# A change to a kernel

A Trainium2 kernel in Tile. Each change is traced through the code before it is run; then its result is given, and at the end why.

## The inputs

From the reference program:

~~~python
D_MODEL = 1024
BATCH = 1
SEQ = 1024
DEPTH = 2
PLE_DIM = 256
N_EVEN = (DEPTH + 1) // 2
N_ODD = DEPTH // 2
A_WIDTH = D_MODEL // 2
A_GROUPS = 4
A_GROUP_DIM = A_WIDTH // A_GROUPS
A_CHUNK = 128
B_HEADS = 4
B_HEAD_DIM = (D_MODEL // 2) // B_HEADS
B_WIDTH = B_HEADS * B_HEAD_DIM
B_CONV = 4
B_CHUNK = 64
C_HEADS = 8
C_HEAD_DIM = D_MODEL // (2 * C_HEADS)
C_VALUE_DIM = 2 * C_HEAD_DIM
Q_BLOCK = 128
D_FF = 4 * D_MODEL
EVEN_IN = 2 * A_WIDTH + 4 * B_WIDTH + 2 * B_HEADS
NORM_EPS = 1e-6
RES_SCALE = 0.5
kernel_name = 'hybrid_gmlp_gdn_diffattn_trunk'
_drawn_inputs = setup_inputs
def setup_inputs(seed: int = 0) -> dict:
    key = jax.random.key(seed)
    ks = jax.random.split(key, 32)
    f32 = jnp.float32
    def normal(k, shape, scale):
        return jax.random.normal(k, shape, f32) * scale
    def gain(k, shape):
        return 1.0 + 0.1 * jax.random.normal(k, shape, f32)
    dt = jnp.exp(jax.random.uniform(ks[9], (N_EVEN, B_HEADS), f32,
                                    minval=math.log(1e-3), maxval=math.log(1e-1)))
    return {
        'x': normal(ks[0], (BATCH, SEQ, D_MODEL), 1.0),
        'p': normal(ks[1], (DEPTH, BATCH, SEQ, PLE_DIM), 1.0),
        'ln_mix_e': gain(ks[2], (N_EVEN, D_MODEL)),
        'w_in_e': normal(ks[3], (N_EVEN, D_MODEL, EVEN_IN), D_MODEL ** -0.5),
        'gmlp_v_gain': gain(ks[4], (N_EVEN, A_WIDTH)),
        'gmlp_ws': normal(ks[5], (N_EVEN, A_GROUPS, A_CHUNK, A_CHUNK), A_CHUNK ** -0.5),
        'gmlp_bs': gain(ks[6], (N_EVEN, A_GROUPS, A_CHUNK)),
        'gdn_conv': normal(ks[7], (N_EVEN, B_CONV, 3 * B_WIDTH), B_CONV ** -0.5),
        'gdn_a_log': jnp.log(jax.random.uniform(ks[8], (N_EVEN, B_HEADS), f32, minval=1.0, maxval=16.0)),
        'gdn_dt_bias': dt + jnp.log(-jnp.expm1(-dt)),
        'gdn_out_gain': gain(ks[10], (N_EVEN, B_HEAD_DIM)),
        'w_out_e': normal(ks[11], (N_EVEN, A_WIDTH + B_WIDTH, D_MODEL), (A_WIDTH + B_WIDTH) ** -0.5 * RES_SCALE),
        'ln_mix_o': gain(ks[12], (N_ODD, D_MODEL)),
        'w_qkv_o': normal(ks[13], (N_ODD, D_MODEL, 3 * C_HEADS * C_VALUE_DIM), D_MODEL ** -0.5),
        'attn_q_gain': gain(ks[14], (N_ODD, C_HEAD_DIM)),
        'attn_k_gain': gain(ks[15], (N_ODD, C_HEAD_DIM)),
        'diff_lambda': normal(ks[16], (N_ODD, 4, C_HEAD_DIM), 0.1),
        'attn_sub_gain': gain(ks[17], (N_ODD, C_VALUE_DIM)),
        'w_out_o': normal(ks[18], (N_ODD, C_HEADS * C_VALUE_DIM, D_MODEL), (C_HEADS * C_VALUE_DIM) ** -0.5 * RES_SCALE),
        'ln_mlp': gain(ks[19], (DEPTH, D_MODEL)),
        'w_mlp1': normal(ks[20], (DEPTH, D_MODEL, D_FF), D_MODEL ** -0.5),
        'w_mlp2': normal(ks[21], (DEPTH, D_FF, D_MODEL), D_FF ** -0.5 * RES_SCALE),
        'ln_ple': gain(ks[22], (DEPTH, D_MODEL)),
        'w_ple_gate': normal(ks[23], (DEPTH, D_MODEL, D_MODEL), D_MODEL ** -0.5),
        'w_ple_proj': normal(ks[24], (DEPTH, PLE_DIM, D_MODEL), PLE_DIM ** -0.5 * RES_SCALE),
    }
def setup_inputs(seed=0):
    import zlib
    import numpy as np
    out = dict(_drawn_inputs(seed))
    spreads = {}
    factors = {'gmlp_v_gain': 3.496,
     'attn_q_gain': 3.067,
     'attn_k_gain': 3.262,
     'ln_ple': 5.002,
     'diff_lambda': 3.143}
    for name, (base, spread) in spreads.items():
        noise = np.random.default_rng([zlib.crc32(name.encode()), seed]).standard_normal(out[name].shape)
        drawn = base * np.exp(spread * noise) if base else spread * noise
        out[name] = __import__('jax').numpy.asarray(drawn.astype(out[name].dtype))
    for name, factor in factors.items():
        out[name] = (out[name] * factor).astype(out[name].dtype)
    return out
~~~

## The kernel

This version passes the check below. Parts that the changes do not touch are left out, as marked.

~~~python
import contextlib
import functools
import itertools
import math
from contextlib import ExitStack
import concourse.bass as bass
import concourse.tile as tile
from concourse import mybir
from concourse.masks import make_identity
F32 = mybir.dt.float32
F32R = mybir.dt.float32r
AF = mybir.ActivationFunctionType
# ... lines 13 to 16 left out
P = 128
D = 1024
S = 1024
KT = D // P
NT = S // P
# ... lines 22 to 25 left out
AHEAD = 7
WB = 12
EARLY = 3000
LAG = 3
# ... lines 30 to 40 stand in the diff
class Ordered:
    def __init__(self, tc):
        self.tc, self.engine = tc, tc.nc.tensor
        self.fill = False
        self.start(0)
    def start(self, lag):
        self.lag, self.last, self.before = lag, None, [None] * lag
        self.floor = None
    def slot(self):
        self.before.append(self.last)
# ... lines 51 to 66 left out
class Weight:
    def __init__(self, T, srcs, nk, m, lo_engine=None, per=2, raws=None):
        self.T, self.srcs, self.nk, self.m, self.per, self.raws = T, srcs, nk, m, per, raws or []
        self.lo_engine = lo_engine or T.nc.vector
        self.tiles = []
        self.pieces = -(-nk // per)
    def split(self, upto=None):
        while len(self.tiles) < min(upto or self.pieces, self.pieces):
            if len(self.raws) == len(self.tiles):
                self.load()
            self.tiles.append(self.T.parts(self.raws[len(self.tiles)], self.lo_engine))
    def load(self):
        ks = slice(len(self.raws) * self.per, min(self.nk, (len(self.raws) + 1) * self.per))
        raw = self.T.raw(ks.stop - ks.start, self.m)
        for ap, c in self.srcs:
            self.T.nc.sync.dma_start(raw[:, :, c : c + ap.shape[1]], ap.rearrange("(k p) m -> p k m", p=P)[:, ks])
        self.raws.append(raw)
    def at(self, k, cols=slice(None)):
        return [x[:, k % self.per, cols] for x in self.tiles[k // self.per]]
class Proj:
    def __init__(self, label, srcs, m, units, n, lo_engine=None):
        self.label, self.srcs, self.m, self.units, self.n, self.lo_engine = label, srcs, m, units, n, lo_engine
class Trunk:
    def __init__(self, tc, ctx):
        self.tc, self.nc = tc, tc.nc
        nc = self.nc
        self.cp = ctx.enter_context(tc.tile_pool(name="const", bufs=1))
        self.wp = ctx.enter_context(tc.tile_pool(name="w", bufs=2))
        self.hp = ctx.enter_context(tc.tile_pool(name="hs", bufs=1))
        ctx.enter_context(tc.tile_pool(name="gap", bufs=1)).tile([P, 8], F32, name="gap")
        self.tp = ctx.enter_context(tc.tile_pool(name="tmp", bufs=TB))
        self.sp = ctx.enter_context(tc.tile_pool(name="small", bufs=2))
# ... lines 99 to 101 left out
        self.dp = ctx.enter_context(tc.tile_pool(name="dram", bufs=1, space=DRAM))
# ... lines 103 to 114 left out
    def nm(self, s):
        self.n += 1
        return f"{s}_{self.n}"
    def tmp(self, cols=HT):
        t = self.tp.tile([P, HT], F32, tag="t", name=self.nm("t"))
        return t if cols == HT else t[:, :cols]
    def slot(self, tag, shape, dt=F32, name="s"):
        return self.rp.tile(shape, dt, tag=tag, name=self.nm(name))
    def aux(self, shape, tag, name):
        return self.ps.tile(shape, F32, tag=tag, name=self.nm(name))
    def mm_ps(self):
        self.turn += 1
        return self.aux([P, HT], self.wide[self.turn % len(self.wide)], "mm")
    def aux_ps(self):
        return self.aux([P, HT], "aux", "aux")
    def raw(self, n, m):
        return self.wp.tile([P, n, m], F32, tag="raw", name=self.nm("raw"), bufs=RB)
    def parts(self, raw, lo_engine):
        hi, lo = (self.wp.tile(list(raw.shape), F32R, tag="w", name=self.nm("w"), bufs=WB) for _ in range(2))
# ... lines 134 to 140 left out
    def stream(self, projs, first=None):
# ... lines 142 to 160 left out
    def mm3(self, ps, a, b, first, last, more=False):
# ... lines 162 to 171 left out
    def split(self, src, hi, lo, lo_engine=None):
        inst = self.nc.scalar.copy(hi, src)
        mark = self.casts.pop(0) if self.casts else None
        if mark:
            self.pe.behind(inst, mark)
        inst = (lo_engine or self.nc.vector).tensor_tensor(lo, src, f32(hi), ALU.subtract)
        if self.first_lo:
            self.pe.behind(inst, self.first_lo)
            self.first_lo = None
        self.split_mark = inst.ins.name
        return hi, lo
# ... lines 183 to 223 left out
    def mlp(self, x, x_tags, gain, w1, w2, gain_next, h_dram, p, last):
# ... lines 225 to 298 left out
        def sums(c):
            s1 = self.slot("B", [P, 2, 2, 256], F32, "s1")
            s1 = [s1[:, i] for i in range(2)]
# ... lines 302 to 335 left out
        def rest(c):
            u, g11 = us.pop(c), g11s.pop(c)
            g12, g21, g22, v, g2 = work()
            s1, s2, s3, a22 = sums(c)
# ... lines 340 to 368 left out
        def chained(c):
            u, g11, x = us.pop(c), g11s.pop(c), xs.pop(c)
            g12, g21, g22, v, g2 = work()
            s1, s2, s3, a22 = sums(c)
# ... lines 373 to 404 left out
        t3, t2, make_t4, make_t1 = operands()
# ... lines 406 to 422 left out
        keep = {}
# ... lines 424 to 429 left out
        def left(n, kt):
# ... lines 431 to 435 left out
            if n == 5:
                s1 = keep[1, kt] = load2(kept(0, kt), 1, 0, kt)
# ... lines 438 to 440 left out
            if n == 3:
                s4 = load2(raw(), 0, 1, kt)
                tt(s4, s4, keep[0, kt], ALU.add)
                return tt(s4, s4, keep[1, kt], ALU.subtract)
            if n == 7:
                s3 = load2(raw(), 1, 0, kt)
# ... lines 447 to 464 left out
        def add(m0, h, ps, done=lambda m, h: None):
# ... lines 466 to 568 left out
    def ple_out(self, pT, acc, gain, wg, wpj, out):
# ... lines 570 to 574 left out
        R = range(4)
# ... lines 576 to 597 left out
        def weight_p(l):
            ws = []
# ... lines 600 to 615 left out
        def projected(i, q, wp, cols=slice(0, HT)):
# ... lines 617 to 627 left out
        def gate(i, q, ps, plus, cols=slice(0, HT)):
# ... lines 629 to 634 left out
        def put(i, l, q, y, pp, pt, cols=slice(0, HT)):
# ... lines 636 to 645 left out
        u.append(self.sp.tile([P, HT], F32, tag="sqs0", name=self.nm("u"), bufs=1))
# ... lines 647 to 650 left out
        u.append(self.sp.tile([P, HT], F32, tag="sqs1", name=self.nm("u"), bufs=1))
        nc.scalar.copy(u[3], pss[3])
        t2 = [self.slot(f"c{8 + k}", [P, HT], F32, "t2") for k in R]
# ... lines 654 to 664 left out
        s1, s2 = ([self.hp.tile([P, HT], F32, tag=f"{n}1{k}", name=self.nm("s")) for k in R] for n in ("hi", "lo"))
# ... lines 666 to 673 left out
        for q in R:
            ps = product(q, a22, t4s)
            w.append(self.slot(f"c{8 + q}", [P, HT], F32, "w"))
            nc.scalar.copy(w[q], ps)
# ... lines 678 to 680 left out
        def make_s3(k):
            z = self.tmp()
            nc.scalar.activation(z, acc[k][1], AF.Copy, scale=gain[:, k : k + 1])
# ... lines 684 to 689 left out
        s1s = left(0, 0, lambda k: s1[k])
# ... lines 691 to 699 left out
        s4s = left(0, 4, lambda k: scaled(s2[k], 4 + k, 0, s2[k], ALU.add))
# ... lines 701 to 703 left out
        for q in R:
            pss.append(product(q, s1s, t1s))
# ... lines 706 to 710 left out
        halves = slice(0, 256), slice(256, HT)
        ys = [gate(0, 3, pss[3], u[3], cols) for cols in halves]
        self.pe.floor = self.pe.mark
        pt = transposed(0, 1, 3)
        for y, cols in zip(ys, halves):
            put(0, 1, 3, y, projected(0, 3, wp, cols), pt, cols)
        self.pe.floor = None
    def idle(self, n):
        for _ in range(n):
            self.pe.matmul(self.unread, lhsT=self.ident, rhs=self.ident, start=True, stop=True)
    def load_x(self, rows, half, gain, h_dram):
# ... lines 722 to 724 left out
        def keep(k, ps):
            xt = self.slot(f"c{k % 4}", [P, HT], F32, "xt")
            (nc.vector.tensor_copy if k % 4 else nc.scalar.copy)(xt, ps)
            nc.sync.dma_start(h_dram[k, :, half * HT : (half + 1) * HT], xt)
# ... lines 729 to 733 left out
        late, his = [], []
        def turn(k, ps, ts):
            for t in ts:
                self.pe.transpose(ps[:, t * P : (t + 1) * P], rows[t][:, k * P : (k + 1) * P], self.ident)
        def bank(k):
            return self.aux([P, HT], "aux" if half else BANKS[k % 4], "aux")
        early = []
        if not half:
            early = [bank(0), bank(1)]
            for ts, n in ((range(2), WAIT[0]), (range(2, 4), WAIT[1])):
                for k in range(2):
                    turn(k, early[k], ts)
# ... lines 746 to 748 left out
        for k in range(KT):
            if early:
                ps = early.pop(0)
            else:
                if not half and k > 3:
                    keep(*late.pop(0))
# ... lines 755 to 757 left out
            self.put_h(k, half, ps, gain[:, k : k + 1])
            his.append(self.hi_mark)
            if not half and k in (1, 3, 5):
                self.casts.append(self.hi_mark)
            late.append((k, ps))
            if half:
                keep(*late.pop())
# ... lines 765 to 770 stand in the diff
            ms = self.sp.tile([P, 4], F32, tag="ms", name=self.nm("ms"))
            nc.vector.tensor_tensor(ms, ss[:, 0], ss[:, 1], ALU.add)
            nc.vector.tensor_scalar(ms, ms, 1.0 / D, EPS, ALU.mult, ALU.add)
            self.take_hs(half, ms)
        while late:
            keep(*late.pop(0))
# ... lines 777 to 801 left out
    def attention(self, w_qkv, w_out, gain_next, h_dram):
# ... lines 803 to 816 left out
        def tok(t):
            return t // 4, slice((t % 4) * P, (t % 4 + 1) * P)
        def proj(label, srcs, t2s, evac):
            def units(w):
                for t2 in t2s:
                    ps = self.mm_ps()
                    for i in range(2):
                        h, c = tok(2 * t2 + i)
                        for k in range(KT):
                            self.mm3(ps[:, 256 * i : 256 * (i + 1)], [x[:, c] for x in hs[h][k]], w.at(k), k == 0, k == KT - 1)
                            if k == 3 or (k == 7 and i == 0):
                                yield None
                    yield evac(t2, ps)
            n = 256 // len(srcs)
            return Proj(label, [(ap, i * n) for i, ap in enumerate(srcs)], 256, units, 4 * len(t2s), nc.gpsimd)
        def proj_qk(hd, qk):
            def evac(t2, ps):
                if not qk:
                    qk.append([self.slot(f"c{2 * (hd % 2) + i}", [P, 4, P], F32, "q") for i in range(2)])
                    qk.append([self.slot(f"c{4 + i}", [P, 4, P], F32, "k") for i in range(2)])
# ... lines 837 to 851 left out
        def proj_v(pr, hf, out):
            def evac(t2, ps):
                if len(out) == pr:
                    out.append(self.slot(f"A{pr % 2}", [P, NT, 256], F32, "v"))
# ... lines 856 to 859 left out
        half = (slice(0, 64), slice(64, P))
        qlow = [self.slot(t, [P, 2, 2 * P], F32R, "ql") for t in ("c13", "d0")]
# ... lines 862 to 895 left out
        class Block:
# ... lines 897 to 906 left out
            def logits(me, r):
# ... lines 908 to 917 left out
                for c in range(nch):
                    k0, k1 = c * HT, min(n, (c + 1) * HT)
# ... lines 920 to 932 left out
            def transpose(me):
                me.aT = []
                for c in range((me.n + HT - 1) // HT):
                    k0, k1 = 4 * c, min(me.b + 1, 4 * c + 4)
# ... lines 937 to 941 left out
            def value(me):
# ... lines 943 to 955 left out
                bs = slice(4 * hf, 4 * hf + 4)
# ... lines 957 to 996 left out
        for _ in range(24):
# ... lines 998 to 1001 left out
        def pump():
            i = state[0] = state[0] + 1
            for (i0, u0), (i1, u1) in zip(marks, marks[1:]):
                if i0 < i <= i1:
                    want = u0 + (u1 - u0) * (i - i0) / (i1 - i0)
                    while state[1] < want:
                        next(fill)
                        state[1] += 1
            if i > TAIL:
                next(tail, None)
        def tails():
            puts = put_halves()
            for hf in range(2):
# ... lines 1015 to 1019 left out
                yield from self.mix_part(hf, KA[hf], w_out, h_dram)
            yield from puts
        tail = tails()
        blocks = []
        for g in range(8 * NB + 2):
            if g < 8 * NB:
                hd, b = divmod(g, NB)
                blocks.append(Block(hd, b))
# ... lines 1028 to 1030 left out
            pump()
# ... lines 1032 to 1035 left out
            pump()
# ... lines 1037 to 1040 left out
            pump()
            if g > 1:
                blocks[g - 2].value()
            pump()
# ... lines 1045 to 1049 left out
        for _ in tail:
            pass
        put_o(7, 0, os[7][0])
        put_o(7, 1, os[7][1])
    def mix_part(self, h, n, w_out, h_dram):
        nc = self.nc
        cols = slice(h * HT, (h + 1) * HT)
        for m in range(KT):
            if m % 2 == 0:
                w = self.weight(w_out[0 : n * P, m * P : (m + 2) * P], n, 256)
            res = self.tmp()
            nc.sync.dma_start(res, h_dram[m, :, cols])
            ps = self.mm_ps()
            for k in range(n):
                self.mm3(ps, w.at(k, slice((m % 2) * P, (m % 2 + 1) * P)), self.mixed[h][k], k == 0, k == n - 1)
# ... lines 1065 to 1067 left out
            nc.sync.dma_start(h_dram[m, :, cols], res)
    def mix_out(self, h, acc, w_out, h_dram, gain_next, k0=0, late=0):
        nc = self.nc
        cols = slice(h * HT, (h + 1) * HT)
        n = KT - k0
# ... lines 1073 to 1075 left out
        if late:
            order[: 2 * n] = sorted(order[: 2 * n], key=lambda o: (o[1] >= n - late, o))
        for m, i in order:
            ml = m % (wide // P)
            if i == 0:
                if ml == 0:
                    w = self.weight(w_out[k0 * P :, m * P : m * P + wide], n, wide, per=512 // wide)
                a = place[m] = acc(m)
                nc.sync.dma_start(a, h_dram[m, :, cols])
                pss[m] = self.mm_ps()
            a, ps = place[m], pss[m]
            k = (i + late) % n
            if h == 1 and k0 and (m, i) == (5, 0):
                self.pe.floor = self.rb_mark
            self.mm3(ps, w.at(k, slice(ml * P, (ml + 1) * P)), self.mixed[h][k0 + k], i == 0, i == n - 1)
# ... lines 1091 to 1096 left out
            nc.sync.dma_start(h_dram[m, :, cols], a)
            yield
        self.sqs_last = self.sqs[h]
        if h == 0:
# ... lines 1101 to 1103 left out
            for m in range(KT):
                a = acc(m)
                inst = nc.vector.scalar_tensor_tensor(a, a, gain_next[:, m : m + 1], self.rb[0], ALU.mult, ALU.mult)
# ... lines 1107 to 1109 left out
                nc.scalar.copy(hi, a)
                lows.append(nc.vector.tensor_tensor(lo, a, f32(hi), ALU.subtract).ins.name)
        yield
# ... lines 1113 to 1119 stand in the diff
        HD = 128
        mk = self.cp.tile([P, 192], F32, name="mk")
        eye, nm1, lm = mk[:, 0:32], mk[:, 32:64], mk[:, 64:192].rearrange("p (l j) -> p l j", j=32)
        carved = [self.slot(f"c{12 + i}", [P, 512], F32, "carved") for i in range(2)]
        used = [0, 0]
        def carve(shape, i=1):
# ... lines 1126 to 1128 left out
            assert used[i] <= 512
# ... lines 1130 to 1140 left out
        aux = self.aux
# ... lines 1142 to 1167 left out
        def gates():
# ... lines 1169 to 1179 left out
            pg = aux([P, 3, NC * G], "aux", "pg")
# ... lines 1181 to 1186 left out
            nc.scalar.copy(hi, pg[:, 0])
            for k in range(2):
                nc.scalar.copy(parts[:, k, 0], f32(hi))
                nc.vector.tensor_tensor(parts[:, k, 1], pg[:, 0], f32(hi), ALU.subtract)
            pt = aux([P, P], "aux", "pgt")
            self.pe.transpose(pt, parts.rearrange("p k q x -> p (k q x)"), self.ident)
            nc.scalar.copy(own[64:P], pt[64:P])
# ... lines 1194 to 1197 left out
        def spatial_weights():
            wsr = self.tmp().rearrange("p (g t) -> p g t", g=G)
            nc.sync.dma_start(wsr, ws.rearrange("g t s -> t g s"))
            pt = aux([P, G, P], "aux", "pws")
# ... lines 1202 to 1206 left out
        def proj_qkv(i, j, hfs):
            def units(w):
                for hf in hfs:
                    if (i, hf) not in qkv:
                        qkv[i, hf] = self.slot(f"A{i + 3 * hf}", [P, G, HT], F32, "qkv")
# ... lines 1212 to 1220 stand in the diff
                        for k in range(0 if first else KT):
                            self.mm3(ps, w.at(k, slice(ml * P, (ml + 1) * P)), hs[hf][k], k == 0, k == KT - 1)
                            if k < KT - 1:
                                yield None
                        cx = self.slot(f"c{10 + m % 2}", [P, 3 + HT], F32, "cx")
                        if hf:
                            nc.vector.tensor_copy(cx[:, 0:3], tails[:, m])
                        else:
                            nc.vector.memset(cx[:, 0:3], 0.0)
                        nc.vector.tensor_tensor(cx[:, 3:], ps, rb[hf], ALU.mult)
                        if not hf:
                            nc.vector.tensor_copy(tails[:, m], cx[:, HT : HT + 3])
                        y = self.tmp()
                        nc.scalar.activation(y, cx[:, 3:], AF.Copy, scale=conv[:, 3, m : m + 1])
                        for tap in range(3):
                            nc.vector.scalar_tensor_tensor(y, cx[:, tap : tap + HT], conv[:, tap, m : m + 1], y, ALU.mult, ALU.add)
                        th = self.tmp()
                        nc.scalar.activation(th, y, AF.Tanh, scale=0.5)
                        nc.vector.scalar_tensor_tensor(qkv[i, hf][:, m % 4], th, 1.0, y, ALU.add, ALU.mult)
                        made.add((i, hf, m % 4))
                        yield None
            c0 = 1024 + i * 512 + j * 256
            return Proj("qkv", [(w_in[:, c0 : c0 + 256], 0)], 256, units, 16 * len(hfs), qkv_lo)
        def proj_tok(label, w, t2, done):
            wide = w.m > 256
            ps = [] if wide else [self.mm_ps()]
            for i in range(2):
                t = 2 * t2 + i
                c = slice((t % 4) * P, (t % 4 + 1) * P)
                if wide:
                    ps.append(self.mm_ps())
# ... lines 1252 to 1256 left out
            yield done(ps if wide else [ps[0][:, 0:256], ps[0][:, 256:512]])
        def proj_z(j):
            def units(w):
                for t2 in range(4):
                    def done(ps):
                        z = self.tmp() if j else self.slot(f"c{2 + t2 % 2}", [P, HT], F32, "z")
                        for i in range(2):
                            if j == 0:
                                nc.vector.tensor_scalar(ba[:, 2 * t2 + i], ps[i][:, 256:264], rt(2 * t2 + i), None, ALU.mult)
                            nc.scalar.activation(z[:, i * 256 : (i + 1) * 256], ps[i][:, 0:256], AF.Copy, scale=rt(2 * t2 + i))
                        th = self.tmp() if j else self.slot(f"c{4 + t2 % 2}", [P, HT], F32, "z")
                        nc.scalar.activation(th, z, AF.Tanh, scale=0.5)
                        nc.vector.scalar_tensor_tensor(z, th, 1.0, z, ALU.add, ALU.mult)
                        nc.gpsimd.tensor_tensor(z.rearrange("p (a d) -> p a d", d=HD), z.rearrange("p (a d) -> p a d", d=HD), bc(og, 4, 1), ALU.mult)
                        nc.sync.dma_start(z_dram[2 * t2 : 2 * t2 + 2, :, j * 256 : (j + 1) * 256].rearrange("t p f -> p t f"), z.rearrange("p (t f) -> p t f", t=2))
                    yield from proj_tok("z", w, t2, done)
                made.add(f"z{j}")
            srcs = [(w_in[:, 2560 + j * 256 : 2816 + j * 256], 0)] + ([(w_in[:, 3072:3080], 256)] if j == 0 else [])
            return Proj("z", srcs, 264 if j == 0 else 256, units, 32, z_lo)
        uv_dram = self.dp.tile([2, NT, P, 512], F32, name="uv_dram")
        def beside(main, side, every, start=0):
            for n, x in enumerate(main):
                if n >= start and n % every == 0:
                    next(side, None)
                yield x
        def proj_uv(col, j):
            def units(w):
                for t2 in range(4):
                    def done(ps):
                        if (col, j) == (0, 1) and t2 < 2:
                            for i in range(2):
                                nc.scalar.activation(guv[0, 0][:, 2 * t2 + i, 256:512], ps[i], AF.Gelu_apprx_tanh, scale=rt(2 * t2 + i))
                            return
                        t = self.tmp()
                        for i in range(2):
                            nc.scalar.activation(t[:, 256 * i : 256 * (i + 1)], ps[i], AF.Gelu_apprx_tanh, scale=rt(2 * t2 + i))
# ... lines 1293 to 1299 stand in the diff
            c0 = col * 512 + j * 256
# ... lines 1301 to 1313 stand in the diff
                for i in range(2):
                    nc.vector.tensor_reduce(mean[:, i], gv[:, 2 * t2 + i].rearrange("p (g d) -> p g d", d=HD), AX.X, ALU.add)
                nc.vector.tensor_scalar(mean, mean, -1.0 / HD, None, ALU.mult)
                sq = self.tmp(HD)
                for i, g, x in part:
                    nc.scalar.activation(sq, x, AF.Square, bias=mean[:, i, g : g + 1], accum_out=var[:, i, g : g + 1])
                nc.vector.tensor_scalar(var, var, 1.0 / HD, EPS, ALU.mult, ALU.add)
                rv = self.sp.tile([P, 2, G], F32, tag="lrv", name=self.nm("rv"))
                nc.gpsimd.tensor_tensor(flat(rv), flat(var), self.mhalf[:, 0:8], ALU.pow)
                nc.vector.tensor_tensor(mean, mean, rv, ALU.mult)
                for i, g, x in part:
                    nc.scalar.activation(x, x, AF.Identity, scale=rv[:, i, g : g + 1], bias=mean[:, i, g : g + 1])
                for i in range(2):
# ... lines 1327 to 1332 stand in the diff
        def gate(hf, hs):
            gu, gv = guv[0, hf], guv[1, hf]
            for t in range(4):
                ps = aux([P, G, HD], "aux", "pgm")
                for i in hs:
                    self.pe.matmul(ps[:, i], lhsT=wT[:, i], rhs=gv[:, t, i * HD : (i + 1) * HD], start=True, stop=True)
                for i in hs:
                    a = gu[:, t, i * HD : (i + 1) * HD]
                    nc.vector.scalar_tensor_tensor(a, ps[:, i], bs[:, i : i + 1], a, ALU.add, ALU.mult)
                yield
            for i in hs:
                pt = aux([P, 4, P], "aux", "pab")
                for t in range(4):
                    self.pe.transpose(pt[:, t], gu[:, t, i * HD : (i + 1) * HD], self.ident)
# ... lines 1347 to 1354 stand in the diff
            yield from gate(0, (2, 3))
        gating = first_gates()
        def second_gates():
            load_u(1)
            yield
            yield from gate(1, range(G))
        def put_ab(hf, k, pt):
            hi = self.hp.tile([P, HT], F32R, tag=f"hi{hf}{k}", name=self.nm("ahi"))
            lo = self.hp.tile([P, HT], F32R, tag=f"lo{hf}{k}", name=self.nm("alo"))
            nc.scalar.copy(hi, flat(pt))
            nc.vector.tensor_tensor(lo, flat(pt), f32(hi), ALU.subtract)
            self.mixed[hf][k] = (hi, lo)
# ... lines 1367 to 1373 stand in the diff
                yield
        spill = self.dp.tile([NC, 2, P, G * P], F32, name="spill")
        diag = self.dp.tile([2, 2, 2, NC // 2, G, 32, 32], F32, name="diag")
# ... lines 1377 to 1380 left out
        def blocks(d, u, rows, cols, n=slice(None)):
            return d[u, n, rows, cols].rearrange("n i j -> i n j")
        nbe = small["nbe"]
        def part(i, c):
            hf = c // 4
            assert all((i, hf, m) in made for m in range(G))
            return qkv[i, hf][:, :, slice((c % 4) * P, (c % 4 + 1) * P)]
# ... lines 1388 to 1392 left out
        def keep(c, i, t):
            nc.sync.dma_start(spill[c, i], flat(t))
# ... lines 1395 to 1398 left out
        def scale(hf):
            cs = slice(4 * hf, 4 * hf + 4)
            rk = inverse_length(flat(lengths[hf]), "rk", 4).rearrange("p (c h) -> p c h", h=G)
            sc = scales[hf] = self.sp.tile([P, 4, G], F32, tag="sc", name=self.nm("sc"), bufs=2)
            nc.vector.scalar_tensor_tensor(sc, rk, -1.0, rk, ALU.mult, ALU.mult)
            nc.vector.tensor_tensor(sc, sc, beta[:, cs], ALU.mult)
            nc.vector.tensor_tensor(nbe[:, cs], sc, ec[:, cs], ALU.mult)
            nc.vector.tensor_tensor(hb[:, cs], hb[:, cs], rk, ALU.mult)
        def keys(c):
            k = part(1, c)
            pt = aux([P, G, P], "tr", "pk")
# ... lines 1410 to 1418 left out
            keep(c, 1, kt)
            if c % 4 == 3:
                scale(c // 4)
        def decay(c):
            w = sums[:, 1, (c % 4) * P : (c % 4 + 1) * P]
            nc.scalar.activation(w, own, AF.Copy, scale=in_chunk[:, c])
            pd = aux([P, G, P], "aux", "pd")
            self.pe.matmul(flat(pd), lhsT=w, rhs=flat(others), start=True, stop=True)
            for other in (1, -1):
                e = ring[:, c % 4] if other > 0 else self.slot(("c2", "c3", "c6", "d0")[c % 4], [P, G, P], F32, "dec")
                nc.scalar.activation(e, pd, AF.Exp, scale=float(other))
                nc.gpsimd.affine_select(e, e, pattern=[[0, G], [-other, P]], base=0, channel_multiplier=other, compare_op=ALU.is_gt if other > 0 else ALU.is_ge, fill=0.0)
            keep(c, 0, e)
        def system(c):
            am, k, sc = ring[:, c % 4], part(1, c), scales[c // 4][:, c % 4]
            pp = aux([P, G, P], "tr" if c > 3 else "aux", "pkk")
            for h in range(G):
                self.pe.matmul(pp[:, h], lhsT=k[:, h], rhs=k[:, h], start=True, stop=True)
            for h in range(G):
                nc.vector.scalar_tensor_tensor(am[:, h], pp[:, h], sc[:, h : h + 1], am[:, h], ALU.mult, ALU.mult)
            for b in range(4):
                z = slice(32 * b, 32 * b + 32)
                nc.sync.dma_start(diag[c % 2, b % 2, b // 2, c // 2].rearrange("h i j -> i h j"), am[z, :, z])
            nc.sync.dma_start(of_chunk(am_dram, c), am)
        sys, low = {}, (slice(0, 64), slice(64, P))
        quad = [[slice(64 * u + 32 * i, 64 * u + 32 * i + 32) for i in range(2)] for u in range(2)]
        def solve():
# ... lines 1446 to 1450 left out
            for u, p in itertools.product(range(2), range(2)):
                nc.sync.dma_start(ay[p][quad[u][1]], blocks(am_dram, u, slice(64 * p + 32, 64 * p + 64), slice(64 * p, 64 * p + 32)))
            xt = self.slot("A0", [P, 2, 16, 64], F32, "xts")
            nc.gpsimd.memset(xt.rearrange("p a n j -> p (a n j)"), 0.0)
            for u in range(2):
                nc.sync.dma_start(blocks(xt_dram, u, low[1], low[0]), xt[low[u], 0])
            a64 = [self.slot(n, [P, 8, 64], F32, "a64") for n in ("c1", "c6")]
            for i, u in itertools.product(range(2), range(2)):
                nc.sync.dma_start(a64[i][low[u]], blocks(am_dram, u, low[1], low[0], slice(8 * i, 8 * i + 8)))
# ... lines 1460 to 1476 left out
            sys.update(dt=dt, d=a, x=x, xt=xt, ay=ay, a64=a64)
        def merge():
            dt, d, xt, ay, a64 = (sys[n] for n in ("dt", "d", "xt", "ay", "a64"))
            xn = flat(sys["x"]).rearrange("p (n j) -> p n j", j=64)
            halves = [slice(16 * p, 16 * p + 16) for p in range(2)]
# ... lines 1482 to 1487 left out
            py = [aux([P, 16, 32], "tr", "py") for _ in range(2)]
            for p in (1, 0):
                for n, u in itertools.product(range(16), range(2)):
                    z0, z1 = quad[u]
                    product(py[p][z0, n], lhsT=ay[p][z1, n], rhs=dt[z1, 16 * p + n])
                for u in range(2):
                    z0 = quad[u][0]
                    if p:
                        nc.vector.tensor_copy(ay[p][z0], py[p][z0])
                    else:
                        inst = nc.scalar.copy(ay[p][z0], py[p][z0])
                last = self.pe.mark
            for u in range(2):
                nc.gpsimd.memset(xn[quad[u][0], :, 32:64], 0.0)
            for i, u in itertools.product((1, 0), range(2)):
                nc.scalar.copy(xt[quad[u][i], 1, :, 32 * i : 32 * i + 32], dt[quad[u][i], halves[1]])
            for i, u in itertools.product(range(2), range(2)):
                self.pe.behind(nc.scalar.copy(xn[quad[u][i], :, 32 * i : 32 * i + 32], d[quad[u][i], halves[0]]), inst.ins.name)
            for i, u in itertools.product((1, 0), range(2)):
                self.pe.behind(nc.scalar.copy(xt[quad[u][i], 0, :, 32 * i : 32 * i + 32], dt[quad[u][i], halves[0]]), inst.ins.name)
            yield
            for p in range(2):
                pz = aux([P, 16, 32], "aux", "pz")
                for n, u in itertools.product(range(16), range(2)):
                    z0 = quad[u][0]
# ... lines 1513 to 1519 stand in the diff
                    nc.sync.dma_start(blocks(xt_dram, u, low[p], low[p]), xt[low[u], p])
            yield
            yt = self.slot("B", [P, 2, 8, 64], F32, "yt")
            for i in range(2):
                py = aux([P, 8, 64], "tr", "py")
                for n, u in itertools.product(range(8), range(2)):
                    product(py[low[u], n], lhsT=a64[i][low[u], n], rhs=xt[low[u], 1, 8 * i + n])
                (nc.vector.tensor_copy if i else nc.scalar.copy)(yt[:, i], py)
# ... lines 1528 to 1530 left out
            for i in (1, 0):
                pz = aux([P, 8, 64], "aux", "pz")
                for n, u in itertools.product(range(8), range(2)):
                    product(pz[low[u], n], lhsT=xn[low[u], 8 * i + n], rhs=yt[low[u], i, n])
                last = self.pe.mark
                (nc.vector.tensor_copy if i else nc.scalar.copy)(z[:, i], pz)
                for u in range(2):
                    nc.sync.dma_start(blocks(xt_dram, u, low[0], low[1], slice(8 * i, 8 * i + 8)), z[low[u], i])
            yield
        mid = {}
        def prep(c):
# ... lines 1542 to 1544 left out
            xt = self.slot(f"c{4 + c % 2}", [P, G, P], F32, "xt")
            nc.sync.dma_start(xt, of_chunk(xt_dram, c))
            yield
            pt = aux([P, G, P], "tr", "pv")
# ... lines 1549 to 1555 left out
            pt = aux([P, G, P], "tr", "pq")
            for h in range(G):
                self.pe.transpose(pt[:, h], q[:, h], self.ident)
            sq = self.slot(("d0", "c6")[c % 2], [P, G, HD], F32, "sq")
# ... lines 1560 to 1564 left out
            pp = aux([P, G, P], "sc", "pkq")
# ... lines 1566 to 1569 left out
            mid[c] = [xt, k, kt, vb, nbe[:, c], q, qk, rq]
            yield
        def step(c, st):
            xt, k, kt, vb, nbe, q, qk, rq = mid.pop(c)
            pk = aux([P, G, HD], "sc", "pks")
# ... lines 1575 to 1578 left out
            po = aux([P, G, HD], "sc", "po1")
# ... lines 1580 to 1582 left out
            nc.vector.tensor_tensor(o, po, bc(ec[:, c], HD), ALU.mult)
            yield
            pv = aux([P, G, HD], "sc", "pvn")
            for h in range(G):
# ... lines 1587 to 1592 stand in the diff
                for h in range(G):
                    self.pe.matmul(pu[:, h], lhsT=kt[:, h], rhs=vn[:, h], start=True, stop=True)
                st2 = self.slot(f"c{7 + (c + 1) % 2}", [P, G, HD], F32, "state")
                for h in range(G):
                    nc.vector.scalar_tensor_tensor(st2[:, h], st[:, h], etot[:, c, h : h + 1], pu[:, h], ALU.mult, ALU.add)
                states.append(st2)
            po = aux([P, G, HD], "sc", "po2")
# ... lines 1600 to 1602 left out
            outs.append((c, o, vn, rq))
            yield
        def emit_out(c, o, vn, rq):
# ... lines 1606 to 1617 left out
            assert "z1" in made
            nc.sync.dma_start(vn, z_dram[c].rearrange("p (h d) -> p h d", d=HD))
            nc.gpsimd.tensor_tensor(o, o, vn, ALU.mult)
            closed.append(c)
        def mixing():
            t = []
            def acc(m):
                if m % 4 == 0 and len(t) == m // 4:
                    t.append(self.slot(("A1", "A0")[m // 4], [P, 4, HT], F32, "acc"))
# ... lines 1627 to 1629 left out
            yield from beside(self.mix_out(0, acc, w_out, h_dram, gain_next, late=G), side, 4, 16)
            for _ in side:
                yield
            self.x0 = [acc(m) for m in range(KT)]
        states = [state]
        fill = itertools.chain(self.stream([
            proj_qkv(1, 0, (0,)), proj_qkv(2, 0, (0,)), proj_qkv(1, 1, (0, 1)), proj_z(0),
# ... lines 1637 to 1643 stand in the diff
            nonlocal done
            self.pe.fill = True
            while done < n:
                next(fill, None)
                done += 1
                if done % 5 == 0:
# ... lines 1650 to 1657 stand in the diff
        for t, ap in ((dtb, dt_bias), (nea, a_log), (og, o_gain)):
            nc.sync.dma_start(t, ap.partition_broadcast(P))
        nc.vector.tensor_scalar(og, og, 0.5, None, ALU.mult)
        for _ in rest_of_x:
            pass
        pump(96)
# ... lines 1664 to 1668 left out
        pump(108)
        def run(g, slot=True):
            with self.tc.high_priority(EARLY):
                end = next(g, 1)
            if not end and slot:
                self.pe.slot()
        def out():
            with self.tc.high_priority(EARLY):
                while outs:
                    emit_out(*outs.pop(0))
# ... lines 1679 to 1681 left out
        def chunk(st, front, n, parts=SLOTS):
            gens = dict(s=st, p=front)
            for what, units in zip(parts, share(n, len(parts))):
# ... lines 1685 to 1689 left out
                pump(done + units)
# ... lines 1691 to 1694 left out
        for i, n in enumerate(share(FILLA, len(SYSTEMS))):
            with self.tc.high_priority(EARLY):
                for what in SYSTEMS[i].split():
                    dict(k=keys, d=decay, s=system)[what[0]](int(what[1]))
            self.pe.slot()
            pump(done + n)
        for n in share(FILLB, 10):
            next(solver)
# ... lines 1703 to 1708 stand in the diff
        f = prep(0)
        run(f, False)
        chunk(none, f, FILLD, ("", "p", "", ""))
# ... lines 1712 to 1719 left out
        while outs:
            emit_out(*outs.pop(0))
        for _ in fill:
            pass
        for _ in put_b(1):
            pass
def trunk(tc, x, p, ln_mix_e, w_in_e, gmlp_v_gain, gmlp_ws, gmlp_bs, gdn_conv, gdn_a_log, gdn_dt_bias, gdn_out_gain,
          w_out_e, ln_mix_o, w_qkv_o, attn_q_gain, attn_k_gain, diff_lambda, attn_sub_gain, w_out_o, ln_mlp, w_mlp1,
          w_mlp2, ln_ple, w_ple_gate, w_ple_proj, masks, out):
    with ExitStack() as ctx:
        T = Trunk(tc, ctx)
        nc = tc.nc
        h_dram = T.dp.tile([KT, P, S], F32, name="h_dram")
        xs = x[0].rearrange("(h u t p) f -> h u p t f", h=2, u=2, p=P)
        def rows(half):
            tiles = [T.slot(("A1", "A2", "A4", "A5")[2 * half + u], [P, 2, D], F32, "x") for u in range(2)]
            n = 2 * D // HT if half == 0 else 2
            for c in range(n):
                cols = slice(c * D // n, (c + 1) * D // n)
                for u in range(2):
                    queue = nc.scalar if half == 0 and c < 2 and u else nc.sync
                    queue.dma_start(tiles[u][:, :, cols], xs[half, u, :, :, cols])
                if half == 0:
                    first.load()
            return [tiles[t // 2][:, t % 2] for t in range(4)]
        cols = T.cp.tile([P, P], F32, name="cols")
        vr = T.tmp()
        T.unread = T.aux([P, P], "sc", "idle")
        T.idle(IDLE)
        first = Weight(T, [(w_in_e[0][:, 1536:1792], 0)], KT, 256)
        nc.scalar.dma_start(vr[0:8, 0:P], ln_mix_e[0].rearrange("(k p) -> k p", p=P))
        x0 = rows(0)
        pt = T.aux_ps()
        T.pe.transpose(pt[:, 0:8], vr[0:8, 0:P], T.ident[0:8, 0:8])
        T.first_lo = nc.vector.tensor_copy(cols[:, 0:8], pt[:, 0:8]).ins.name
        gain = [cols[:, i : i + 8] for i in (0, 8, 24, 40, 16, 32)]
# ... lines 1756 to 1766 stand in the diff
            nc.sync.dma_start(vr[24:40, 0:P], ln_ple.rearrange("l (k p) -> (l k) p", p=P))
            nc.sync.dma_start(vr[40:48, 0:P], ln_mix_o[0].rearrange("(k p) -> k p", p=P))
            nc.sync.dma_start(vr[48:96, 0:P], gdn_conv[0].rearrange("t (m p) -> (t m) p", p=P))
            nc.sync.dma_start(vr[96:100, 0:P], gmlp_bs[0])
            pt = T.aux_ps()
# ... lines 1772 to 1778 stand in the diff
            accs = [None] * 4
            def acc_of(m, h):
                i = 2 * h + m // 4
                if accs[i] is None:
                    accs[i] = T.slot(f"A{i}", [P, 4, HT], F32, "acc")
                return accs[i][:, m % 4]
            if layer:
                T.new_hs()
                for _ in T.mix_out(0, lambda m: acc_of(m, 0), w_out_o[0], h_dram, gain[4], KA[0]):
                    pass
            for _ in T.mix_out(1, lambda m: acc_of(m, 1), (w_out_e, w_out_o)[layer][0], h_dram, gain[3 * layer + 1], KA[1] * layer):
                pass
            x = [[acc_of(m, 0) for m in range(KT)] if layer else T.x0, [acc_of(m, 1) for m in range(KT)]]
            T.wide = ("mm", "tr", "aux", "sc")
            acc, pT = T.mlp(x, (("A0", "A1") if layer else ("A1", "A0"), ("A2", "A3")), gain[3 * layer + 1], w_mlp1[layer], w_mlp2[layer], gain[3 * layer + 2], h_dram, p[layer, 0], layer == 1)
            T.wide = ("mm", "sc" if layer else "tr")
            if layer:
                T.ple_out(pT, acc, gain[5], w_ple_gate[1], w_ple_proj[1], out[0])
                break
            T.ple(pT, acc, w_ple_gate[0], w_ple_proj[0], gain[3], h_dram)
            T.wide = ("mm",)
            T.attention(w_qkv_o[0], w_out_o[0], gain[4], h_dram)
_INS = ['x', 'p', 'ln_mix_e', 'w_in_e', 'gmlp_v_gain', 'gmlp_ws', 'gmlp_bs', 'gdn_conv', 'gdn_a_log', 'gdn_dt_bias',
        'gdn_out_gain', 'w_out_e', 'ln_mix_o', 'w_qkv_o', 'attn_q_gain', 'attn_k_gain', 'diff_lambda', 'attn_sub_gain',
# ... lines 1803 to 1812 left out
def kernel(**inputs):
# ... lines 1814 to 1816 left out
    from concourse import mybir as _mybir
    from concourse.bass_utils import run_bass_kernel_spmd as _run
    nc = _bacc.Bacc("TRN2", target_bir_lowering=False, num_devices=1)
    arrays, args = {}, []
    for name in _INS + ['masks']:
        a = _np.ascontiguousarray(inputs[name]) if name != 'masks' else _masks()
        arrays[f"in_{name}_dram"] = a
        args.append(nc.dram_tensor(f"in_{name}_dram", a.shape, _mybir.dt.from_np(a.dtype), kind="ExternalInput").ap())
    for i, (shape, dtype) in enumerate(_OUTS):
        dt = _mybir.dt.from_np(_np.dtype(dtype))
        args.append(nc.dram_tensor(f"out_{i}_dram", shape, dt, kind="ExternalOutput").ap())
# ... lines 1828 to 1831 left out
~~~

## The check

Each version is built for the chip and then run in the instruction-level simulator with its race detector on. The run must end, and the outputs must be finite and agree with the reference within bounds. A version can fail by a data race, a semaphore race, a deadlock, NaN or inf, wrong values, a read of memory that it has not written, or a refusal by the build. The simulator fills memory that was never written with NaN and refuses most reads of bytes that still belong to an earlier tile. Tile gives a tile its slot at its first write; tiles of one tag take their slots in the order in which the code first writes them, while other ready work may be reordered; a deadlock over slots is found when the kernel is built. The race detector takes semaphore waits and drains, with what follows from them, as order. Queue order serves between TensorE's matmuls and transposes, except in the row-tile case below; on another engine it does not order a compute instruction's write after an earlier compute instruction's read, whatever the distance. It also counts as data races, when nothing orders them, two engines on one PSUM bank and 32-partition quadrant, reads included; two matmuls from different row tiles of one tiling mode into one bank and quadrant; and two Pool instructions in which different Q7 cores both read or both write the same 16 partitions, the cores being counted from each operand's start partition. A wait on an engine's compute instruction covers its earlier compute instructions. Most reads of SBUF or PSUM bytes last written under another tensor's name are refused, padding included.

## Change 1, to the kernel above

~~~diff
--- before.py
+++ after.py
@@ -30,11 +30,11 @@
 KA = (6, 5)
 MARKS = ((64, 50), (192, 144), (223, 168))
 TAIL = 220
-FILLA, FILLB, FILLC, FILLD = 62, 36, 28, 29
+FILLA, FILLB, FILLC, FILLD = 62, 36, 27, 29
 IDLE = 6
-WAIT = 5, 1
+WAIT = 3, 1
 BANKS = "aux", "aux", "tr", "tr"
-SYSTEMS = "k0 k1,k2 k3 d0,d1 s0,d2 s1 k4,d3 s2 k5,s3 k6 k7 d4,d5 s4,d6 s5,d7 s6,s7,,,,,".split(",")
+SYSTEMS = "k0 k1,k2 k3 d0,d1 s0,d2 s1 k4,d3 s2 k5,s3 k6 k7,d4 d5,d6 s4,d7 s5,s6,s7,,,,".split(",")
 FILLS = (20, 20, 20, 20, 26, 26, 28, 28)
 def f32(ap):
     return ap.bitcast(F32)
@@ -765,6 +765,8 @@
                 if k % 4 > 1:
                     squares(k // 4, k % 2)
             yield
+        while len(late) > 2:
+            keep(*late.pop(0))
         with contextlib.nullcontext() if half else self.tc.high_priority(EARLY):
             for i in range(0 if half else 4):
                 squares(i // 2, i % 2)
@@ -1113,7 +1115,7 @@
     def normed(self, a, m, h, gain):
         self.nc.vector.scalar_tensor_tensor(a, a, gain[:, m : m + 1], self.rb[h], ALU.mult, ALU.mult)
         return a
-    def even_mix(self, first, rows_of_rest, rest_of_x, w_in, ws, bs, conv, a_log, dt_bias, v_gain, o_gain, masks, w_out, gain_next, h_dram):
+    def even_mix(self, first, x_first, rows_of_rest, rest_of_x, w_in, ws, bs, conv, a_log, dt_bias, v_gain, o_gain, masks, w_out, gain_next, h_dram):
         nc = self.nc
         NC = NT
         G = 4
@@ -1212,9 +1214,15 @@
                     first = (i, hf, j) == (1, 0, 0)
                     pss = [self.mm_ps() for _ in range(2)] if first else []
                     for k, ml in itertools.product(range(KT), range(2)) if first else ():
+                        if k and ml == 0:
+                            next(x_first)
                         self.mm3(pss[ml], w.at(k, slice(ml * P, (ml + 1) * P)), hs_first[k], k == 0, k == KT - 1)
                         if k < KT - 1:
                             yield None
+                    if first:
+                        for _ in x_first:
+                            pass
+                        next(rows_of_rest, None)
                     for ml in range(2):
                         m = i * 4 + j * 2 + ml
                         ps = pss[ml] if first else self.mm_ps()
@@ -1293,7 +1301,7 @@
                         nc.sync.dma_start(uv_dram[col, 2 * t2 : 2 * t2 + 2, :, j * 256 : (j + 1) * 256].rearrange("t p f -> p t f"), t.rearrange("p (t f) -> p t f", t=2))
                     yield from proj_tok("uv", w, t2, done)
             def with_gates(w):
-                yield from beside(units(w), gating, 2, 0 if j else 24)
+                yield from beside(units(w), gating, 2, 0 if j else 20)
                 if j:
                     for _ in gating:
                         yield None
@@ -1301,13 +1309,14 @@
             return Proj("uv", [(w_in[:, c0 : c0 + 256], 0)], 256, units if col else with_gates, 32, uv_lo)
         guv = {}
         def norm_v(hf):
-            assert len(closed) >= 4
+            assert len(closed if hf else valued) >= 4
             gv = guv[1, hf] = self.slot(("A2", "A0")[hf], [P, 4, 512], F32, "guv")
             vg = self.slot("c10", [P, 512], F32, "vg")
             nc.sync.dma_start(vg, v_gain.partition_broadcast(P))
             for t2 in range(2):
-                ts = slice(2 * t2, 2 * t2 + 2)
-                nc.sync.dma_start(gv[:, ts], uv_dram[1, 4 * hf + 2 * t2 : 4 * hf + 2 * t2 + 2].rearrange("t p f -> p t f"))
+                nc.sync.dma_start(gv[:, 2 * t2 : 2 * t2 + 2], uv_dram[1, 4 * hf + 2 * t2 : 4 * hf + 2 * t2 + 2].rearrange("t p f -> p t f"))
+            yield
+            for t2 in range(2):
                 mean = self.sp.tile([P, 2, G], F32, tag="lmean", name=self.nm("mean"))
                 var = self.sp.tile([P, 2, G], F32, tag="lvar", name=self.nm("var"))
                 part = [(i, g, gv[:, 2 * t2 + i, g * HD : (g + 1) * HD]) for i in range(2) for g in range(G)]
@@ -1327,6 +1336,7 @@
                     nc.vector.tensor_tensor(gv[:, 2 * t2 + i], gv[:, 2 * t2 + i], vg, ALU.mult)
                 yield
         def load_u(hf):
+            assert len(closed) >= 4
             gu = guv[0, hf] = self.slot(("A1", "A2")[hf], [P, 4, 512], F32, "guv")
             h1 = (256, 512)[hf]
             nc.sync.dma_start(gu[:, :, 0:h1], uv_dram[0, 4 * hf : 4 * hf + 4, :, 0:h1].rearrange("t p f -> p t f"))
@@ -1347,8 +1357,8 @@
                 put_ab(hf, i, pt)
                 yield
         def first_gates():
+            yield from norm_v(0)
             load_u(0)
-            yield from norm_v(0)
             yield from put_b(0)
             yield from norm_v(1)
             yield from gate(0, (0, 1))
@@ -1367,7 +1377,7 @@
         def put_b(hf):
             assert len(closed) >= 4 * (hf + 1)
             for i in range(G):
-                pt = aux([P, 4, P], "aux", "pab")
+                pt = aux([P, 4, P], ("aux", "sc")[hf * (1 - i % 2)], "pab")
                 for t in range(4):
                     self.pe.transpose(pt[:, t], qkv[0, hf][:, i, t * P : (t + 1) * P], self.ident)
                 put_ab(hf, 4 + i, pt)
@@ -1513,7 +1523,7 @@
                     product(pz[z0, n], lhsT=d[z0, 16 * p + n], rhs=ay[p][z0, n])
                 last = self.pe.mark
                 for u in range(2):
-                    nc.vector.tensor_copy(xt[quad[u][0], p, :, 32:64], pz[quad[u][0]])
+                    (nc.scalar.copy if p else nc.vector.tensor_copy)(xt[quad[u][0], p, :, 32:64], pz[quad[u][0]])
                 for u in range(2 * (p == 0)):
                     nc.vector.transpose(xn[quad[u][1], :, 0:32], pz[quad[u][0]])
                 for u in range(2):
@@ -1587,6 +1597,7 @@
                 self.pe.matmul(pv[:, h], lhsT=xt[:, h], rhs=vb[:, h], start=True, stop=True)
             vn = k
             nc.scalar.copy(vn, pv)
+            valued.append(c)
             yield
             if c < NC - 1:
                 pu = aux([P, G, HD], "sc", "pst")
@@ -1637,7 +1648,7 @@
             proj_qkv(1, 0, (1,)), proj_qkv(2, 1, (0, 1)),
             proj_uv(1, 0), proj_uv(1, 1), proj_qkv(2, 0, (1,)), proj_qkv(0, 0, (0,)), proj_qkv(0, 1, (0, 1)),
             proj_z(1), proj_qkv(0, 0, (1,)), proj_uv(0, 0), proj_uv(0, 1)], first), mixing())
-        closed = []
+        closed, valued = [], []
         outs = []
         done = 0
         def pump(n):
@@ -1650,8 +1661,9 @@
                     next(rest_of_x, None)
             self.pe.fill = False
         pump(2)
+        next(rows_of_rest)
+        pump(16)
         self.wide = ("mm", "sc")
-        rows_of_rest()
         for t, c in ((U, 0), (V, P), (mk, 2 * P)):
             nc.sync.dma_start(t, masks[:, c : c + t.shape[1]])
         pump(64)
@@ -1703,6 +1715,8 @@
             self.pe.slot()
             pump(done + n)
         next(solver, None)
+        self.pe.slot()
+        pump(done + 1)
         self.wide = ("mm",)
         merger = merge()
         chunk(none, merger, FILLC, "pppp")
@@ -1756,11 +1770,13 @@
         conv = cols[:, 48:96].rearrange("p (t m) -> p t m", m=12)
         lam_init = 0.8 - 0.6 * math.exp(-0.3)
         T.new_hs()
-        for _ in T.load_x(x0, 0, gain[0], h_dram):
-            pass
+        x_first = T.load_x(x0, 0, gain[0], h_dram)
+        for _ in range(2):
+            next(x_first)
         x1 = []
         def rows_of_rest():
             x1.extend(rows(1))
+            yield
             vr = T.tmp()
             nc.vector.memset(vr[:, 0:P], 0.0)
             nc.sync.dma_start(vr[8:24, 0:P], ln_mlp.rearrange("l (k p) -> (l k) p", p=P))
@@ -1772,7 +1788,7 @@
             T.pe.transpose(pt[:, 0:P], vr[:, 0:P], T.ident)
             nc.vector.tensor_copy(cols[:, 8:], pt[:, 8:P])
         rest = T.load_x(x1, 1, gain[0], h_dram)
-        T.even_mix(first, rows_of_rest, rest, w_in_e[0], gmlp_ws[0], cols[:, 96:100], conv, gdn_a_log[0], gdn_dt_bias[0], gmlp_v_gain[0], gdn_out_gain[0], masks, w_out_e[0], gain[1], h_dram)
+        T.even_mix(first, x_first, rows_of_rest(), rest, w_in_e[0], gmlp_ws[0], cols[:, 96:100], conv, gdn_a_log[0], gdn_dt_bias[0], gmlp_v_gain[0], gdn_out_gain[0], masks, w_out_e[0], gain[1], h_dram)
         T.attn_consts(attn_q_gain[0], attn_k_gain[0], diff_lambda[0], attn_sub_gain[0], lam_init)
         for layer in range(2):
             T.wide = ("mm", "tr")
~~~

### Trace

1. Hunks in order.
- Constants: `FILLC` 28→27, `WAIT[0]` 5→3, `SYSTEMS` respaced for chunks 4 to 7.
- `load_x`: a new `while len(late) > 2: keep(...)` before the squares; PSUM tags `aux`/`tr`, slots `c0`..`c3`.
- `even_mix` takes `x_first`; the first `proj_qkv` advances it between matmuls, drains it, then resumes `rows_of_rest`.
- `with_gates`: `gating` starts at unit 20, not 24.
- `norm_v`: assert on `valued` for half 0, both `gv` loads first, then a `yield`; slots `A2`/`A0`, `c10`.
- `load_u` gains an assert and moves behind `norm_v(0)`; slot `A1`.
- `put_b(1)`: PSUM tag alternates `sc`/`aux`.
- `merge`: for `p == 1` the copy out of `pz` moves to ScalarE.
- `step` appends to `valued`.
- `pump(2)`, `next(rows_of_rest)`, `pump(16)`, then `self.wide` changes; one more slot and unit after the solver.
- `trunk`: `load_x` of half 0 advanced twice only; `rows_of_rest` becomes a generator.

2. `SYSTEMS`. Old entries: ten named plus five empty, 15. New: "k0 k1", "k2 k3 d0", "d1 s0", "d2 s1 k4", "d3 s2 k5", "s3 k6 k7", "d4 d5", "d6 s4", "d7 s5", "s6", "s7", four empty, 15 again. `decay(c)` writes `ring[:, c % 4]`, which `system(c-4)` last uses: d4 after s0, d5 after s1, d6 after s2, d7 after s3 (entry 6 against entry 9). `system(4)` needs `scales[1]`, made by `keys(7)` in entry 6; s4 is in entry 8. Each s(c) follows d(c). Producer precedes consumer throughout. Unit total: `FILLC` loses one, `pump(done + 1)` adds one.

3. Count of `next(x_first)`. The k loop of `load_x` has one printed `yield` per trip, 8 in all. `trunk` takes 2 (k = 0, 1). `if k and ml == 0: next(x_first)` fires for k = 1..7, seven times. Calls 3 to 8 emit `put_h` for k = 2..7, so `put_h(k+1)` is traced before the matmul on `hs_first[k]`; the matmul at k = 6 follows `put_h(7)`. The call at k = 7 is the ninth against eight printed yields. Does it raise `StopIteration`? Between the new drain and `take_hs` the lines number as: hunk ends at `squares(i // 2, i % 2)` (old 770), and 771 onward is printed without a yield, up to `while late`. Lines 777 to 801 are left out and may continue `load_x`; lines 729 to 733, 746 to 748 and 755 to 757 are also left out. Whether a ninth yield exists is not decided by the printed text. The extra `for _ in x_first: pass` after the loop tolerates both an exhausted and a live generator. With a leading or trailing yield the count fits; without one the build stops. This stays open.

4. `hs_first` and `rb`. They are bound in lines 1130 to 1167, left out. Before the change `take_hs(0, ms)` ran before `even_mix`; now it runs inside the stream, at the latest in the drain loop, which comes before `nc.vector.tensor_tensor(cx[:, 3:], ps, rb[hf], ALU.mult)`. If the names refer to containers filled later, the order holds; the binding is not printed.

5. Wide tags of the first projection. `pump(2)` creates both `pss` at the start, under the `self.wide` in force before `("mm", "sc")`, as before. Units of the first part: 16 matmul pairs minus the two at k = 7 give 14 yields. `pump(2)` does units 1, 2; `pump(16)` does 3 to 14, then unit 15 holds k = 7, the drain, `next(rows_of_rest, None)` and the ml = 0 epilogue, unit 16 the ml = 1 epilogue. `next(rows_of_rest)` (first half, `rows(1)`) is traced after unit 2, so the resume in unit 15 is the second call and loads `vr`. `conv`, in `cols[:, 48:96]`, is written by `tensor_copy(cols[:, 8:], ...)` there, before the `scale=conv[:, 3, ...]` read in the same unit. That read is covered.

6. `rest_of_x` inside `pump(16)`. `if done % 5 == 0:` fires at 5, 10, 15; lines 1650 and part of the condition are unprinted. `x1` is filled after unit 2, so `rows[t]` exists. Half 1 takes `aux` banks. At done = 5, `x_first` has emitted k ≤ 3 (calls at unit 3 and 5), `late` holds banks `aux`, `aux`, `tr`, `tr`. If half 1 asks for a third `aux` tile while both are held until `keep`, the keep is traced at unit 7 (k = 4); Tile gives slots at first write in code order per tag, and `keep(0)` depends on its bank and on `c0`, which half 1's `keep(0)` at done = 5 writes first. Half 0's `keep(0)` (ScalarE copy) is then behind the half-1 transpose waiting for `aux`, but `keep(1)`, traced at unit 9, takes `c1` before half 1 does at done = 10, so it can run first and free the other `aux` bank. No cycle follows from the printed lines. The guard on that call is left out.

7. The new drain. After k = 7, `late` for half 0 holds k = 4..7 (keeps of 0..3 popped at k = 4..7). `while len(late) > 2` keeps 4 and 5, the two `aux` banks, before the squares; 6 and 7 (`tr`) follow `take_hs`. `rows_of_rest` then takes `T.aux_ps()` with both `aux` released. For half 1 `late` is empty. `keep` reads banks also read by `put_h`; Tile serialises two engines on one bank of a tile, which orders them.

8. `norm_v(0)` and `load_u(0)`. `gv` takes `A2`. `qkv` slots are `A{i + 3*hf}`: `A2` is `qkv[2, 0]`, values of chunks 0 to 3, `A1` the keys. `vn = k` reuses the key tile and `emit_out` still uses it, hence `closed` guards `A1`, and `valued` (appended after `pv` is copied) guards `A2`. `first_gates` reaches `load_u(0)` after three yields of `norm_v`: with `beside(..., 2, 20)` calls at n = 20, 22, 24 end on yields and n = 26 runs `load_u`, two units later than the old n = 24 where `closed >= 4` held. `FILLC` net shift is zero. `valued >= 4` at n = 20 depends on the `FILLS` shares in unprinted lines. `guv[0, 0]` is written in `proj_uv(0, 1)`, after `load_u(0)` at n = 26 of `proj_uv(0, 0)`; n = 26 is below the roughly 32 units. `vg` in `c10`: the last `cx` user, `proj_qkv(0, 0, (1,))`, ends before `proj_uv(0, 0)`.

9. `put_b`. Index `hf * (1 - i % 2)`: half 0 always `aux`; half 1 gives `sc`, `aux`, `sc`, `aux`. Shape `[P, 4, P]` fp32 is 2 KiB, one bank, as other `sc` tiles. `put_b(1)` runs after the last `step`, so `sc` is free.

10. `merge`. For p = 1 ScalarE copies `pz[quad[u][0]]` to the same partitions of `xt`, 32 partitions, legal from PSUM; the vector transpose runs only for p = 0, so no second engine reads that bank. The block `xt[quad[u][0], 1, :, 32:64]` is read by the DMA and `product` afterwards as traced dependencies.

11. Weighing. No printed line yields a certain fault. Possible ones: the ninth `next(x_first)` (build refusal), a slot cycle from interleaving, the asserts at units 20 and 26. The riskiest new access is the early `gv` write into `A2`, closed by `assert len(closed if hf else valued) >= 4` and slot release after the last read of `qkv[2, 0]`. The forecast is a pass.

Verdict before the run: it passes the check (chance of passing: 66 in 100).

### Result

The version passed the check.

## Why change 1 passed

A near version read memory that it had not written, or went out of bounds:

~~~text
RuntimeError: Attempt to read data for sbuf tensor cols_94 (id: 10) accessed memory that's uninitialized
~~~

From that version to this one:

~~~diff
--- before.py
+++ after.py
@@ -1220,6 +1220,8 @@
                         if k < KT - 1:
                             yield None
-                    for _ in x_first if first else ():
-                        pass
+                    if first:
+                        for _ in x_first:
+                            pass
+                        next(rows_of_rest, None)
                     for ml in range(2):
                         m = i * 4 + j * 2 + ml
@@ -1663,5 +1665,4 @@
         pump(16)
         self.wide = ("mm", "sc")
-        next(rows_of_rest, None)
         for t, c in ((U, 0), (V, P), (mk, 2 * P)):
             nc.sync.dma_start(t, masks[:, c : c + t.shape[1]])
~~~

The easiest place to break was the fill of `cols[:, 8:]`. `rows_of_rest` is now a generator, and its second half ends in `nc.vector.tensor_copy(cols[:, 8:], pt[:, 8:P])`. `conv` is `cols[:, 48:96]`; until that copy only `cols[:, 0:8]` is written.

The deciding rule comes from the code and the message: Tile orders a read behind writes traced before it, so the copy must be traced before the first `conv` read. The first projection yields 14 times for k = 0 to 6. If `stream` passes yields on one for one (left out), units 15 and 16 hold the epilogues for m = 4 and 5, both inside `pump(16)`.

This version places `next(rows_of_rest, None)` in the `if first:` block, ahead of `for ml in range(2)`, so the copy precedes `scale=conv[:, 3, m : m + 1]`. The near version placed it after `pump(16)`, behind those epilogues, and the run stopped on an uninitialised read of `cols_94`. The message names no instruction; the read is likely that activation, at column 48 + 36 + 4 = 88. In the original kernel `rows_of_rest()` ran whole after `pump(2)`, well before the epilogue. A chip run is not run.

The trace in hindsight. The forecast was right. Step 5 decided it: the resume of `rows_of_rest` in unit 15 writes `cols[:, 8:]` before `conv` is read. Step 11 ranked the `gv` write riskiest; the near version failed at `cols`.

Step 6 is false in "lines 1650 and part of the condition are unprinted" and in "The guard on that call is left out": `next(rest_of_x, None)` is printed directly under `if done % 5 == 0:`, so it fires at 5, 10 and 15.

Steps 3, 4 and 8 rested on left-out lines, and step 6's k values on step 3's yield placement. The pass settles that nine `next(x_first)` calls succeed, `hs_first` and `rb` resolve, no slot cycle forms, and the `valued` and `closed` asserts hold.

To carry over. When a setup function becomes a generator resumed among other work, find the first traced reader of each tile it fills, counting the units of each `pump`, and check that the resume is traced before that reader.
